# A change to a kernel

A Trainium2 kernel in raw Bass. Each change is traced through the code before it is run; then its result is given, and at the end why.

## The inputs

From the reference program:

~~~python
D_MODEL = 1024
BATCH = 1
SEQ = 256
DEPTH = 1
HEAD_DIM = 64
W_BR = D_MODEL // 2
N_BRANCH = 3
H_A = W_BR // HEAD_DIM
MOBA_BLOCK = 256
MOBA_TOPK = 3
MOBA_QCHUNK = 32
DIL_PAIRS = ((128, 1), (512, 4), (2048, 16))
N_DIL = len(DIL_PAIRS)
H_B = W_BR // HEAD_DIM
DIL_QCHUNK = 64
H_C = W_BR // HEAD_DIM
KV_C = 2
SWA_WINDOW = 128
N_BUCKETS = 32
REL_MAX_DIST = 2048
H_TOT = H_A + N_DIL * H_B + H_C
OFF_A = 0
OFF_B = H_A
OFF_C = H_A + N_DIL * H_B
EPS = 1e-6
NEG_INF = -1e30
SPLIT_SIZES = ([W_BR] * 4
               + [N_DIL * W_BR] * 3 + [W_BR]
               + [W_BR, KV_C * HEAD_DIM, KV_C * HEAD_DIM, W_BR]
               + [N_BRANCH * D_MODEL])
C_IN = int(sum(SPLIT_SIZES))
SPLIT_POINTS = [int(v) for v in np.cumsum(SPLIT_SIZES)[:-1]]
D_MIX = D_MODEL
ATTN_HEADS = (D_MIX // 2) // HEAD_DIM
ATTN_DIM = ATTN_HEADS * HEAD_DIM
CONV_DIM = D_MIX - ATTN_DIM
CONV_K = 3
IDX_HEADS = 8
IDX_DIM = 64
IDX_SCALE = (IDX_DIM ** -0.5) * (IDX_HEADS ** -0.5)
def setup_inputs(seed=0):
    out = dict(first_inputs(seed))
    for name, value in second_inputs(seed + 1).items():
        if name != "x":
            out[name + "_2"] = value
    return out
def setup_inputs(seed=0):
    import zlib
    import numpy as np
    out = dict(_drawn_inputs(seed))
    spreads = {}
    factors = {'ln_g': 3.984,
     'qk_g': 5.259,
     'sinks': 56.136,
     'norm1_g_2': 8.825,
     'q_norm_g_2': 64.0,
     'k_norm_g_2': 64.0,
     'kidx_norm_g_2': 48.888,
     'norm2_g_2': 8.0,
     'w_router_2': 3.931,
     'router_bias_2': 8.0,
     'w1_2': 3.971,
     'w3_2': 3.718,
     'w2_2': 3.7,
     'ws1_2': 3.541,
     'ws3_2': 3.36,
     'ws2_2': 3.353}
    for name, (base, spread) in spreads.items():
        noise = np.random.default_rng([zlib.crc32(name.encode()), seed]).standard_normal(out[name].shape)
        drawn = base * np.exp(spread * noise) if base else spread * noise
        out[name] = __import__('jax').numpy.asarray(drawn.astype(out[name].dtype))
    for name, factor in factors.items():
        out[name] = (out[name] * factor).astype(out[name].dtype)
    return out
~~~

## The kernel

This version passes the check below. Parts that the changes do not touch are left out, as marked.

~~~python
import math
import numpy as np
import concourse.bass as bass
from concourse import mybir
from contextlib import ExitStack
F32 = mybir.dt.float32
F32R = mybir.dt.float32r
I32 = mybir.dt.int32
ALU = mybir.AluOpType
ACT = mybir.ActivationFunctionType
AX = mybir.AxisListType
P = 128
TOK = 256
NT = TOK // P
DM = 1024
KT = DM // P
HD = 64
# ... lines 18 to 31 left out
CH = 512
# ... lines 33 to 36 left out
CHUNKS = (
# ... lines 38 to 67 left out
        for hf in range(2):
# ... lines 69 to 132 left out
        it = next((queue[k][0] for k in order if queue[k] and ready(queue[k][0]) <= now), None)
# ... lines 134 to 144 left out
        if it[0] in ("flip", "value"):
            us *= len(units_of(it[1]))
        if it[0] in ("score", "score_rest"):
# ... lines 148 to 150 left out
        if it[0] in ("turn", "turn_branch", "ada_out"):
# ... lines 152 to 162 left out
    for it in steps:
        if it[0] in SPLIT_OF and (SPLIT_OF[it[0]], it[1]) not in jobs:
            jobs.append((SPLIT_OF[it[0]], it[1]))
    s = []
    for it in steps:
        s.append(it)
        first = {("xmod", 0, 0, 1): 0, ("xlo", 0, 0, 1): 1, ("xmod", 0, 1, 0): 2, ("xlo", 0, 1, 0): 3}
        if it in first:
            s.append(("split",) + jobs[0] + (first[it],))
        if it in (("xsum", 1, 1), ("xlo", 1, 0, 1), ("value", 31)):
# ... lines 173 to 193 left out
def make_schedule():
    filled = first_block()
    s = [("start",), ("xsum", 0, 0), ("xscale", 0, 0), ("xsum", 0, 1), ("xturn", 0, 0), ("xmod", 0, 0, 0), ("xscale", 0, 1),
         ("xlo", 0, 0, 0), ("xmod", 0, 0, 1), ("xlo", 0, 0, 1), filled[0], ("xturn", 0, 1), ("xmod", 0, 1, 0), ("xlo", 0, 1, 0),
         ("xmod", 0, 1, 1), ("xlo", 0, 1, 1)] + filled[1:]
    def take(k):
        for _ in range(k):
            if groups:
                s.extend(groups.pop(0))
    s.insert(s.index(("half", "proj", len(CHUNKS) - 1, 1)) + 1, ("turn_merged", 0))
    s += [("half", "out1", 0, 0), ("turn_merged", 1), ("out1", 0, 0), ("out1", 0, 1), ("out1", 1, 0),
          ("xsum", 1, 0), ("xscale", 1, 0), ("half", "out1", 1, 1), ("xturn", 1, 0), ("xmod", 1, 0, 0), ("xlo", 1, 0, 0),
          ("out1", 1, 1), ("xsum", 1, 1), ("xmod", 1, 0, 1), ("xlo", 1, 0, 1), ("xscale", 1, 1), ("half", "proj2", 0, 0),
          ("xturn", 1, 1), ("xmod", 1, 1, 0), ("xlo", 1, 1, 0), ("xmod", 1, 1, 1), ("xlo", 1, 1, 1)]
    groups = [[("proj2", c, t)] for c in (0, 1, 2, 3, 5, 4, 6, 7) for t in range(NT)]
# ... lines 209 to 213 left out
    s.append(("turn2", 0))
# ... lines 215 to 221 left out
    s.append(("turn2", 1))
    for n in range(24, 32, 2):
        s += [("score", n), ("score", n + 1), ("score_rest", n), ("exp", n), ("score_rest", n + 1), ("exp", n + 1)]
        if n > 26:
            s += [("value", n - 4), ("value", n - 3)]
        if n > 24:
            s += [("flip", n - 2), ("flip", n - 1)]
        take(1)
    s += [("flip", 30), ("flip", 31)] + [("value", n) for n in range(28, 32)] + [("mix_conv",), ("turn_branch", 3)]
    s += [("out2", 0, 0), ("out2", 0, 1), ("out2", 1, 0), ("xsum", 2, 0), ("xscale", 2, 0), ("half", "out2", 1, 1),
          ("xturn", 2, 0), ("xmod", 2, 0, 0), ("xmod", 2, 0, 1), ("out2", 1, 1), ("xsum", 2, 1), ("route", 0), ("xscale", 2, 1),
          ("h2_turn", 0), ("xturn", 2, 1), ("xmod", 2, 1, 0), ("xmod", 2, 1, 1), ("route", 1), ("h2_turn", 1), ("router",)]
# ... lines 234 to 259 left out
RESULTS = [it[1:] if it[0] == "drain" else it for it in SCHEDULE if it[0] not in SPLIT_OF and it[0] not in ("branch", "half")]
HALVED = {it[1:] for it in SCHEDULE if it[0] == "half"}
FIRST_STEPS = {("out1", 1, 1): 6, ("out2", 1, 1): 6}
USE = {it: n for n, it in enumerate(BANKED)}
HEADS = [it[1] for it in SCHEDULE if it[0] == "score"]
UNITS = [(n, g) for n in HEADS for g in range(len(units_of(n)) if n < 24 else 1)]
UNIT = {ng: u for u, ng in enumerate(UNITS)}
N_BIAS = sum(n < 24 for n, _ in UNITS)
# ... lines 268 to 272 left out
for _it in SCHEDULE:
    if _it[0] == "turn":
        TURNS.append(_it)
    if _it[0] == "turn_branch":
# ... lines 277 to 279 left out
    if _it[0] == "xturn":
# ... lines 281 to 283 left out
    if _it[0] == "turn2":
        TURNS += [_it + (g, t) for g in TURNED_ROWS[_it[1]] for t in range(NT)]
TURN = {it: n for n, it in enumerate(TURNS)}
NORMED = [it for it in BANKED if (it[0] == "proj" and CHUNKS[it[1]][0] in ("q", "k", "kv"))
          or (it[0] == "proj2" and CHUNKS2[it[1]][0] in ("q2", "k2", "kiwi"))]
NTH_NORM = {it: n for n, it in enumerate(NORMED)}
GATED = [it for it in BANKED if it[0] == "proj" and CHUNKS[it[1]][0] == "silu"]
# ... lines 291 to 296 stand in the diff
N_LATE = 6
NV = 2 * N_EXP
NCOL = 4 * NT
MAX_WORK = N_EXP + TOK * 8 // (P + 1)
def build(nc, a, out):
    ctx = ExitStack()
    with ctx:
# ... lines 304 to 306 left out
        def S(name):
            if name not in sems:
                sems[name] = ctx.enter_context(nc.semaphore(name))
            return sems[name]
# ... lines 311 to 316 left out
        ones = sb("ones", [P, P])
# ... lines 318 to 320 left out
        g2 = sb("g2", [P, 3, HD])
# ... lines 322 to 325 left out
        mod = sb("mod_cols", [P, 4, KT])
# ... lines 327 to 331 left out
        qn = sb("qn", [P, 2, CH])
        attention = ExitStack()
        ring = sb("ring", [P, RING, 4096], F32, attention)
        w_parts = [sb(f"w_{z}", [P, KT, CH], F32R, attention) for z in ("hi", "lo")]
        a_parts = [sb(f"a_{z}", [P, KT, TOK], F32R, attention) for z in ("hi", "lo")]
        ada_acc = sb("ada_acc", [P, 2, CH], F32, attention)
        sq = sb("squares", [P, CH], F32, attention)
        L = sb("logits", [P, 2, 3, 386], F32, attention)
        PT = sb("probsT", [P, 2, 3, 384], F32, attention)
# ... lines 341 to 343 left out
        turned_x = [spare[:, 1152 + CH * r:1152 + CH * (r + 1)] for r in range(2)]
# ... lines 345 to 353 left out
        egate = sb("silu_gate", [P, CH], F32, first)
        gates = sb("branch_gates", [P, 2, CH], F32, first)
# ... lines 356 to 389 left out
        ranks = sb("ranks", [P, NT, NV], F32, routing)
# ... lines 391 to 433 left out
        bank = [ctx.enter_context(nc.psum_tensor(f"bank{i}", [P, 512], F32)) for i in range(8)]
        proj_b, score_b, flip_b, value_b, turn_b = bank[0:2], bank[2:4], bank[4:6], bank[6], bank[7]
        wide_b = [turn_b, score_b[0]]
        rows_b = [turn_b, value_b]
        acc_b, up_b, y_b = bank[0:4], bank[4:6], bank[6:8]
        hidden_b, turned_b = bank[4], bank[5]
# ... lines 440 to 485 left out
        def half_ready(eng, j, h):
            eng.wait_ge(S(f"ring_loaded_{j % RING}_{h}"), 16 * len(range(j % RING, j + 1, RING)))
# ... lines 488 to 491 left out
        def _(sp):
            d_rows = "(p k) n -> p k n"
            def load_half(j, h):
# ... lines 495 to 504 left out
                rows = slice(KT // 2 * h, KT // 2 * h + KT // 2)
                if kind in ("w_in", "w_in_2"):
                    _, c0, w, _ = {"w_in": CHUNKS, "w_in_2": CHUNKS2}[kind][arg[0]]
                    src = a[kind][0].rearrange(d_rows, k=KT)[:, rows, c0:c0 + w]
                    sp.dma_start(view(j, split_kind(kind, arg[0])[0])[:, rows, :], src).then_inc(done, 16)
# ... lines 510 to 512 left out
                elif kind in ("w_out", "w_out_2"):
                    src = a[kind][0].rearrange("(k p) n -> p k n", p=P)[:, rows, CH * arg[0]:CH * arg[0] + CH]
                    sp.dma_start(view(j, "k8")[:, rows, :], src).then_inc(done, 16)
# ... lines 516 to 623 left out
        def _(gp):
            gp.memset(half_neg[:, :], -0.5).then_inc(S("ones_set"), 1)
            gp.memset(ones[:, :], 1.0).then_inc(S("ones_set"), 1)
            gp.wait_ge(S("ones_set"), 2)
# ... lines 628 to 636 left out
            for it in RESULTS:
                if it[0] == "xsum":
                    inverse_root(2 + it[2], 1, DM, "x_squared", 2 * it[1] + it[2] + 1, "x_rstd")
                if it == ("xsum", 0, 1):
# ... lines 641 to 648 left out
                    for h in range(2):
                        gp.dma_start(qk_g[HD * h:HD * h + HD, :], a["qk_g"][0].rearrange("g d -> d g")).then_inc(small, 16)
                    gp.dma_start(sinks[:, :], a["sinks"].to_broadcast([P, 8])).then_inc(small, 16)
                    for i, name in enumerate(("q_norm_g_2", "k_norm_g_2", "kidx_norm_g_2")):
                        gp.dma_start(g2[:, i, :], a[name].to_broadcast([P, HD])).then_inc(small, 16)
# ... lines 654 to 663 left out
                if it[0] == "split" and it[1:] in POOL_PIECES:
                    _, name, arg, p = it
# ... lines 666 to 676 left out
                if it[0] == "router":
                    gp.wait_ge(S("consts_loaded"), 16)
                    gp.wait_ge(S("turned"), TURN["xturn", 2, 1, 1] + 1)
                    for t in range(NT):
                        gp.tensor_scalar(pcol[:, :, 4 * t + 2], consts[:, C_COL:C_COL + 1].to_broadcast([P, NV]),
                                         float(t * P), None, ALU.add).then_inc(S("token_columns"), 1)
# ... lines 683 to 719 left out
        def _(act):
# ... lines 721 to 727 left out
            def round_turned_x(m, t, q):
                act.wait_ge(S("turn_free"), TURN["xturn", m, t, q] + 1)
# ... lines 730 to 733 left out
            for it in RESULTS:
                if it[0] == "xsum":
                    _, m, t = it
# ... lines 737 to 743 left out
                if it[0] == "xmod" and it[1] == 2 and it[3] == 1:
                    t = it[2]
                    act.wait_ge(S("mod_ready"), 2)
                    act.wait_ge(S("turned"), TURN["xturn", 2, t, 1] + 1)
                    for b in range(4):
                        k = 4 + b
                        act.activation(xT[:, k, t * P:(t + 1) * P], score_b[0][:, b * P:(b + 1) * P], ACT.Identity,
                                       scale=mod[:, 3, k:k + 1], bias=mod[:, 2, k:k + 1]).then_inc(S("x_late"), 1)
                    act.wait_ge(S("x_late"), 4 * t + 4)
                    act.wait_ge(S("turn_free"), TURN["xturn", 2, t, 0] + 1)
# ... lines 754 to 757 left out
                if it[0] == "split":
                    _, name, arg, p = it
# ... lines 760 to 774 left out
                if it[0] in ("proj", "proj2"):
                    n = USE[it]
                    kind, _, w, dst = (CHUNKS if it[0] == "proj" else CHUNKS2)[it[1]]
                    ps = proj_b[n % 2]
                    if it in NTH_NORM:
# ... lines 780 to 784 left out
                        act.activation(sq[:, 0:w], ps[:, 0:w], ACT.Square).then_inc(S("squared"), 1)
# ... lines 786 to 788 left out
                        if kind in ("q", "k"):
                            act.activation(qn[:, m % 2, :], ps[:, :], ACT.Copy).then_inc(S("rows_copied"), 1)
                        elif kind == "kv":
                            act.activation(qn[:, m % 2, 256:384], ps[:, 0:128], ACT.Copy).then_inc(S("rows_copied"), 1)
                            act.activation(V[:, t, 2048:2176], ps[:, 128:256], ACT.Copy).then_inc(S("v_copied"), 1)
                        else:
# ... lines 795 to 797 left out
                            if kind == "kiwi":
                                act.activation(wi[:, t, :], ps[:, 64:72], ACT.Copy).then_inc(S("wi_ready"), 1)
# ... lines 800 to 805 left out
                    if kind in ("v", "v2", "xc"):
# ... lines 807 to 810 left out
                        act.activation(o, ps[:, :], ACT.Copy).then_inc(S(f"bank_free_{n % 2}"), 1)
                    if kind in ("silu", "gate"):
# ... lines 813 to 819 left out
                        else:
# ... lines 821 to 823 left out
                            act.activation(egate[:, :], ps[:, :], ACT.Tanh, scale=0.5).then_inc(S("gate_tanh"), 1)
                if it[0] == "turn":
                    k = TURN[it]
                    kind, _, _, dst = CHUNKS[it[1]]
# ... lines 828 to 886 left out
                if it[0] == "flip":
# ... lines 888 to 890 left out
                    for g in range(ng):
# ... lines 892 to 895 left out
                        act.activation(probsT_of(n)[:, g, :], flip_b[u % 2][:, 0:384], ACT.Copy).then_inc(S("probsT"), 1)
                if it[0] == "h2_turn":
                    t = it[1]
                    for q in range(2):
                        act.wait_ge(S("h2_turned"), 2 * t + q + 1)
                        act.activation(h2[:, t, q * CH:(q + 1) * CH], bank[2 * t + q][:, :], ACT.Copy).then_inc(S("h2_copied"), 1)
# ... lines 902 to 927 left out
            with act.Fori(0, -(-MAX_WORK // BODY)) as m4, act.If(n_work > m4 * BODY):
                for r in range(BODY):
                    i = m4 * BODY + r
                    with act.If(n_work > i):
# ... lines 932 to 940 left out
                        act.activation(hs[:, 0, :], hidden_b[:, 0:ED], ACT.Silu).then_inc(S("silu_done"), 1)
# ... lines 942 to 953 left out
        def _(dve):
# ... lines 955 to 963 left out
            for it in RESULTS:
                kind0 = it[0]
                if kind0 == "xscale":
                    _, m, t = it
# ... lines 968 to 971 left out
                    if t:
                        dve.wait_ge(S("turned"), TURN["xturn", m, 0, 1] + 1)
                    dve.wait_ge(S("x_rstd"), 2 * m + t + 1)
                    dve.tensor_scalar(xn, (x if m else G)[:, t, :], rstd[:, 2 + t, 0:1], None, ALU.mult).then_inc(S("x_scaled"), 1)
                if kind0 == "xmod" and (it[1], it[3]) != (2, 1):
                    _, m, t, q = it
# ... lines 978 to 981 left out
                    dve.wait_ge(S("turned"), TURN["xturn", m, t, q] + 1)
# ... lines 983 to 997 left out
                if kind0 == "xlo":
                    _, m, t, q = it
                    dve.wait_ge(S("a_hi"), 8 * m + 2 * t + q + 1)
                    sl = (slice(None), slice(4 * q, 4 * q + 4), slice(t * P, (t + 1) * P))
                    dve.tensor_tensor(a_parts[1][sl], turned_x[q].rearrange("p (b n) -> p b n", b=4),
                                      a_parts[0][sl].bitcast(F32), ALU.subtract).then_inc(S("a_lo"), 1)
# ... lines 1004 to 1018 left out
                if kind0 == "split" and it[1:] not in POOL_PIECES:
                    _, name, arg, p = it
# ... lines 1021 to 1040 left out
                if it == ("turn_branch", 3):
                    for t in range(NT):
                        dve.wait_ge(S("a_hi"), 14 + t + 1)
                        sl = (slice(None), slice(WK, 2 * WK), slice(t * P, (t + 1) * P))
                        dve.tensor_tensor(a_parts[1][sl], turn_b[:, :].rearrange("p (b n) -> p b n", b=4),
                                          a_parts[0][sl].bitcast(F32), ALU.subtract).then_inc(S("turn_free"), 1)
                if kind0 == "scale_rows":
                    m, t = NTH_NORM[it[1:]], it[3]
                    kind, _, _, dst = (CHUNKS if it[1] == "proj" else CHUNKS2)[it[2]]
# ... lines 1050 to 1069 left out
                if kind0 in ("proj", "proj2"):
                    n, t = USE[it], it[2]
                    kind, _, w, dst = (CHUNKS if kind0 == "proj" else CHUNKS2)[it[1]]
                    ps = proj_b[n % 2]
# ... lines 1074 to 1084 left out
                    elif kind == "qi":
                        dve.wait_ge(S("bank_full"), n + 1)
                        dve.tensor_copy(R[:, t, dst:dst + 8, :], ps[:, :].rearrange("p (h d) -> p h d", d=HD))\
                           .then_inc(free, 1)
                    elif kind == "gate":
                        pass
                    elif kind == "silu":
                        dve.wait_ge(S("gate_tanh"), NTH_GATE[it] + 1)
                        if dst == 2:
                            dve.wait_ge(S("turned"), TURN["turn_branch", 0, t] + 1)
                        dve.scalar_tensor_tensor(out=O[:, dst % 2, t, :], in0=egate[:, :], scalar=1.0, in1=ps[:, :],
                                                 op0=ALU.add, op1=ALU.mult).then_inc(free, 1)
                    else:
                        v = ps[:, :].rearrange("p (c n) -> p c n", c=2)
                        dve.wait_ge(S("bank_full"), n + 1)
                        if kind == "cg":
                            bank_taken(dve, USE["proj2", it[1] - 1, t])
# ... lines 1102 to 1105 left out
                        else:
                            bank_taken(dve, USE["proj2", it[1] - 1, t])
                            dve.wait_ge(S("late_loaded"), 16 * N_LATE)
                            dve.wait_ge(S("u_pad"), 1)
                            for c in range(2):
# ... lines 1111 to 1114 left out
                                elif t:
# ... lines 1116 to 1126 left out
                if kind0 == "branch":
                    _, i, hf, t = it
                    n = USE[it]
                    g0 = G[:, t, hf * CH:hf * CH + CH]
# ... lines 1131 to 1141 left out
                if kind0 == "out1":
                    _, hf, t = it
                    n = USE[it]
                    o = x[:, t, hf * CH:hf * CH + CH]
# ... lines 1146 to 1148 left out
                if kind0 == "out2":
                    _, hf, t = it
                    n = USE[it]
                    o = x[:, t, hf * CH:hf * CH + CH]
                    tmp = qn[:, n % 2, :]
                    dve.wait_ge(S("bank_full"), n + 1)
                    dve.tensor_tensor(tmp, proj_b[n % 2][:, :], gate_bc[:, 0, hf * CH:hf * CH + CH], ALU.mult)\
# ... lines 1156 to 1158 left out
                if kind0 == "ada":
                    _, c, k = it
# ... lines 1161 to 1173 left out
                if kind0 == "ada_out":
# ... lines 1175 to 1179 left out
                    if s in (2, 5):
                        o = gate_bc[:, s // 3, hf * CH:(hf + 1) * CH]
                        dve.tensor_tensor(o, o, turn_b[:, :], ALU.add).then_inc(S("turn_free"), 1)
# ... lines 1183 to 1189 stand in the diff
                    n = it[1]
                    i = HEADS.index(n)
                    ng = len(units_of(n)) if n < 24 else 1
                    sink = 1 if 16 <= n < 24 else 0
                    buf = logits_of(n)
                    for g in range(0 if kind0 == "score" else 2, min(2, ng) if kind0 == "score" else ng):
                        u = UNIT[n, g]
                        prior = prior_of(n)
                        if prior is not None and g == 0:
# ... lines 1199 to 1207 left out
                        ps = score_b[u % 2]
                        dve.tensor_tensor(buf[:, g, 0:P], ps[:, 0:P], add[0], ALU.add).then_inc(S("logits_half"), 1)
                        dve.tensor_tensor(buf[:, g, P + 1:3 * P + 1], ps[:, P:3 * P], add[1], ALU.add)\
# ... lines 1211 to 1225 left out
                if kind0 == "flip":
                    i = HEADS.index(it[1])
                    dve.wait_ge(S("probs"), 2 * i + 2)
                    if i >= 8:
                        dve.wait_ge(S("valued"), 2 * i - 14)
                    dve.reciprocal(rden[:, i % 8, :], den[:, i % 8, :]).then_inc(S("rden_ready"), 1)
                if kind0 == "value":
# ... lines 1233 to 1235 left out
                    for t in range(NT):
                        dve.wait_ge(S("value_product"), 2 * i + 2)
                        ps = value_of(n, t)
                        if n < 24:
                            o = O[:, n // 8 % 2, t, HD * (n % 8):HD * (n % 8) + HD]
                            if n % 8 == 0 and t == 0:
                                c = [k for k, ch in enumerate(CHUNKS) if ch[0] == "silu"][n // 8]
                                bank_taken(dve, USE["proj", c, 1])
                            dve.scalar_tensor_tensor(out=o, in0=ps, scalar=rden[:, i % 8, t:t + 1], in1=o,
                                                     op0=ALU.mult, op1=ALU.mult).then_inc(S("valued"), 1)
                        else:
                            o = O2[:, t, HD * (n - 24):HD * (n - 24) + HD]
                            dve.tensor_scalar(o, ps, rden[:, i % 8, t:t + 1], None, ALU.mult).then_inc(S("valued"), 1)
                if kind0 == "angles":
# ... lines 1250 to 1260 left out
                    c2 = float(np.float32(np.floor((2 * math.pi - c1) * 2 ** 20) / 2 ** 20))
# ... lines 1262 to 1271 left out
                if kind0 == "rope":
# ... lines 1273 to 1275 left out
                    dve.wait_ge(S("normed"), NTH_NORM["proj2", (1, 3)[it[1]], 1] + 1)
                    if it[1] == 0:
                        for t in range(NT):
                            bank_taken(dve, USE["proj2", 0, t])
# ... lines 1280 to 1321 left out
                if kind0 == "router":
                    dve.wait_ge(S("router_product"), NT)
                    z = value_b[:, 0:NT * N_EXP].rearrange("p (t e) -> p t e", t=NT)
                    dve.tensor_scalar(rarg[:, 0], z, 0.0, None, ALU.min).then_inc(S("router_args"), 1)
# ... lines 1326 to 1352 left out
                    for t in range(NT):
                        chain(dve.tensor_tensor(ranks[:, t, :], y_b[0][:, NV * t:NV * t + NV],
                                                consts[:, C_THR_ROW:C_THR_ROW + NV], ALU.subtract))
                        chain(dve.tensor_tensor(ranks[:, t, :], ranks[:, t, :], taken[:, t, :], ALU.mult))
                        dve.tensor_scalar(ranks[:, t, :], ranks[:, t, :], -FAR, None, ALU.add)\
                           .then_inc(S("ranks_ready"), 1)
                    dve.wait_ge(S("places_counted"), 1)
                    chain(dve.tensor_copy(place[:, :], y_b[1][:, 0:1]))
# ... lines 1361 to 1365 left out
                    for t in range(NT):
# ... lines 1367 to 1370 left out
                        chain(dve.tensor_copy(pcol[:, :, 4 * t + 3], ranks[:, t, :]))
                    dve.wait_ge(S("ranks_turned"), 1)
                    dve.tensor_copy(prow[:, :], y_b[0][:, 0:TOK]).then_inc(S("rows_turned"), 1)
                    dve.wait_ge(S("list_product"), 1)
                    dve.tensor_copy(work[0:1, 1:1 + 2 * NV], y_b[1][0:1, 0:2 * NV]).then_inc(S("work_ready"), 1)
                    dve.tensor_copy(work[0:1, 0:1], y_b[1][0:1, 2 * NV:2 * NV + 1]).then_inc(S("work_ready"), 1)
            def take_tokens(i, r):
                dve.wait_ge(S("tokens_product"), i + 1)
                dve.tensor_reduce(gcol[:, r, :], hidden_b[:, 0:2], AX.X, ALU.add).then_inc(S("gates_ready"), 1)
                dve.tensor_copy(tok[:, r, :], hidden_b[:, 2:3]).then_inc(S("tokens_ready"), 1)
            def rest_of_rows(i):
                for q in range(2):
                    dve.wait_ge(S(f"x_hi_ready_{q}"), i + 1)
                    sl = slice(4 * q, 4 * q + 4)
                    dve.tensor_tensor(xe_lo[:, sl, :], y_b[q][:, :].rearrange("p (b n) -> p b n", b=4),
# ... lines 1386 to 1405 left out
            with dve.Fori(0, -(-MAX_WORK // BODY)) as m4, dve.If(n_work > m4 * BODY):
                for r in range(BODY):
                    i = m4 * BODY + r
                    with dve.If(n_work > i):
# ... lines 1410 to 1417 left out
                        dve.tensor_tensor(he, hs[:, 0, :], hidden_b[:, ED:2 * ED], ALU.mult).then_inc(S("h_done"), 1)
                        rest_of_rows(i + 1)
                        dve.wait_ge(S("h_hi_ready"), i + 1)
                        dve.tensor_tensor(h_lo[:, :, :], turned_b[:, 0:ED].rearrange("p (f n) -> p f n", f=FT),
# ... lines 1422 to 1425 left out
                        for hf in range(2):
                            dve.wait_ge(S(f"y_hi_{hf}"), i + 1)
                            c = slice(hf * CH, (hf + 1) * CH)
                            dve.scalar_tensor_tensor(out=y_lo[:, c], in0=y_b[hf][:, :], scalar=gcol[:, r, 0:1],
# ... lines 1430 to 1432 left out
            for t in range(NT):
                for hf in range(2):
                    tmp = qn[:, hf, :]
                    o = x[:, t, hf * CH:hf * CH + CH]
                    dve.tensor_tensor(tmp, acc_b[2 * t + hf][:, :], gate_bc[:, 1, hf * CH:hf * CH + CH], ALU.mult)\
# ... lines 1438 to 1441 left out
        def _(pe):
# ... lines 1443 to 1447 left out
                if k >= 1 and (n == 0 or k >= 2):
                    pe.wait_ge(S("turn_free"), k if n == 0 else k - 1)
            def use_bank(n):
# ... lines 1451 to 1461 stand in the diff
                    for q in range(2):
                        wide_bank(TURN[it + (q,)], 2 * t + q)
                        for b in range(4):
# ... lines 1465 to 1471 left out
                if kind0 in SPLIT_OF or kind0 == "half":
                    first_half, it = kind0 == "half", it[1:] if kind0 == "half" else it
# ... lines 1474 to 1476 left out
                    m = SPLITS.index((name, arg))
                    kind, w = split_kind(name, arg)
                    begins = first_half or it not in HALVED
# ... lines 1480 to 1485 stand in the diff
                        if kind0 == "out2":
                            pe.wait_ge(S("a_lo"), 10)
                            pe.wait_ge(S("turn_free"), TURN["turn_branch", 3, 1] + 1)
                    conv = kind0 == "proj2" and CHUNKS2[arg][0] in ("xc", "cg", "bg")
                    for q in range(2 if conv else 1):
                        ct = 2 * t + q
                        for k in ks:
                            if (name, arg) in (SPLITS[0], ("w_in_2", 0)) and k % 4 == 0:
                                pe.wait_ge(S("a_lo"), (0 if kind0 == "proj" else 4) + 2 * t + k // 4 + 1)
                            if t == 0 and q == 0 and k % 2 == 0:
                                low_part_ready(pe, m, k // 2)
                            for z, (za, zw) in enumerate(PASSES):
                                start, stop = (k == 0 and z == 0), (k == KT - 1 and z == 2)
                                if conv:
# ... lines 1500 to 1507 stand in the diff
                        mm.then_inc(S("bank_full"), 1)
                    if first_half:
                        continue
# ... lines 1511 to 1516 stand in the diff
                        job_ready(pe, j)
                        pe.wait_ge(S("turn_free"), TURN["turn_branch", i, 1] + 1)
                    wv = view(j, "k4")
                    for k in range(WK):
                        mm = pe.matmul(ps[:, :], OT[:, k, t * P:(t + 1) * P], wv[:, k, hf * CH:hf * CH + CH],
                                       start=(k == 0), stop=(k == WK - 1))
                    mm.then_inc(S("bank_full"), 1)
                if kind0 == "turn":
                    _, c, t = it
                    k = TURN[it]
                    m = NTH_NORM["proj", c, t]
# ... lines 1528 to 1530 left out
                    for b in range(nb):
                        mm = pe.transpose(turn_b[:, b * P:(b + 1) * P], qn[:, m % 2, b * P:(b + 1) * P], ident)
                    mm.then_inc(S("turned"), 1)
                if kind0 == "turn_branch":
# ... lines 1535 to 1540 stand in the diff
                            mm = pe.transpose(turn_b[:, b * P:(b + 1) * P], src, ident)
                        mm.then_inc(S("turned"), 1)
                if kind0 == "turn_merged":
                    t = it[1]
# ... lines 1545 to 1549 left out
                            k = 4 * q + b
                            mm = pe.transpose(wide_b[q][:, b * P:(b + 1) * P], G[:, t, k * P:(k + 1) * P], ident)
                        mm.then_inc(S("turned"), 1)
                if kind0 == "turn2":
# ... lines 1554 to 1559 stand in the diff
                                mm = pe.transpose(rows_b[t][:, b * P:(b + 1) * P],
                                                  R[:, t, r0:r0 + 2, :].rearrange("p h d -> p (h d)"), ident)
                            mm.then_inc(S("turned"), 1)
                if kind0 == "ada_out":
                    c = it[1]
                    s, hf = c // 2, c % 2
                    pe.wait_ge(S("ada_summed"), c + 1)
                    turn_bank(TURN[it])
                    acc = ada_acc[:, c % 2, :]
                    if s in (2, 5):
# ... lines 1570 to 1576 stand in the diff
                    n = it[1]
                    ng = len(units_of(n)) if n < 24 else 1
                    for g in range(0 if kind0 == "score" else 2, min(2, ng) if kind0 == "score" else ng):
                        u = UNIT[n, g]
                        if u >= 2:
                            pe.wait_ge(S("logits"), u - 1)
                        if n < 24:
                            qp, kp, half, _, _ = units_of(n)[g]
                            q, kk = qT[HD * half:HD * half + HD, qp, :], kT[HD * half:HD * half + HD, kp, :]
# ... lines 1586 to 1588 left out
                        else:
                            h = n - 24
                            half = h % 2
                            q, kk = T2[HD * half:HD * half + HD, h // 2, :], T2[HD * half:HD * half + HD, 4 + h // 2, :]
                            if h == 0:
                                pe.wait_ge(S("relu_done"), 8)
                                pe.wait_ge(S("turn_free"), TURN["turn2", 1, 1, 1] + 1)
                        ps = score_b[u % 2]
                        pe.matmul(ps[:, 0:P], q[:, 0:P], kk[:, 0:P], start=True, stop=True)
                        pe.matmul(ps[:, P:3 * P], q[:, P:2 * P], kk, start=True, stop=True).then_inc(S("scored"), 1)
                if kind0 == "index":
                    h = it[1]
                    half = h % 2
                    if h == 0:
                        pe.wait_ge(S("turn_free"), TURN["turn2", 0, 3, 1] + 1)
# ... lines 1604 to 1606 left out
                    q, kk = T2[HD * half:HD * half + HD, 8 + h // 2, :], T2[HD * half:HD * half + HD, 12, :]
                    ps = score_b[h % 2]
                    pe.matmul(ps[:, 0:P], q[:, 0:P], kk[:, 0:P], start=True, stop=True)
                    pe.matmul(ps[:, P:3 * P], q[:, P:2 * P], kk, start=True, stop=True).then_inc(S("index_product"), 1)
                if kind0 == "flip":
                    n = it[1]
                    i = HEADS.index(n)
# ... lines 1614 to 1619 stand in the diff
                            mm = pe.transpose(flip_b[u % 2][:, b * P:(b + 1) * P], logits_of(n)[:, g, lo:lo + P], ident)
                        mm.then_inc(S("flipped"), 1)
                if kind0 == "value":
                    n = it[1]
                    i = HEADS.index(n)
                    ng = len(units_of(n)) if n < 24 else 1
                    pe.wait_ge(S("probsT"), UNIT[n, ng - 1] + 1)
                    if n in (0, 8, 16):
                        c = {0: 2, 8: 12, 16: 15}[n]
                        bank_taken(pe, USE["proj", c, 1])
                    if n == 0:
                        pe.wait_ge(S("rel_ready"), 1)
                    if n == 24:
                        bank_taken(pe, USE["proj2", 4, 1])
                    if i >= 1:
                        pe.wait_ge(S("valued"), 2 * i if n < 25 else 2 * i - 2)
                    if n == 25:
                        pe.wait_ge(S("turn_free"), TURN["turn2", 1, 1, 1] + 1)
                    for t in range(NT):
                        o = value_of(n, t)
                        parts = [(g, kb) for g in range(ng) for kb in range(t + 1)]
                        for z, (g, kb) in enumerate(parts):
                            v = V[:, kb, units_of(n)[g][3]:units_of(n)[g][3] + HD] if n < 24 \
                                else V2[:, kb, HD * (n - 24):HD * (n - 24) + HD]
                            lo = 0 if t == 0 else P + P * kb
                            mm = pe.matmul(o, probsT_of(n)[:, g, lo:lo + P], v, start=(z == 0), stop=(z == len(parts) - 1))
# ... lines 1646 to 1651 stand in the diff
                        mm = pe.matmul(value_b[:, N_EXP * t:N_EXP * t + N_EXP], xT[:, k, t * P:(t + 1) * P], w_router[:, k, :],
                                       start=(k == 0), stop=(k == KT - 1))
                    mm.then_inc(S("router_product"), 1)
                if kind0 == "h2_turn":
                    t = it[1]
                    for q in range(2):
                        if t == 0:
                            bank_taken(pe, USE["out2", 1, q])
# ... lines 1660 to 1669 left out
            def down(w2, f, first_of_all):
                for t in range(NT):
                    for hf in range(2):
                        mm = pe.matmul(acc_b[2 * t + hf][:, :], hT[:, f, t * P:(t + 1) * P], w2[:, f, hf * CH:hf * CH + CH],
                                       start=first_of_all, stop=False, skip_group_check=True)
# ... lines 1675 to 1685 stand in the diff
            pe.matmul(y_b[0][:, NV:2 * NV], tri, taken[:, 1, :], start=False, stop=True)
            for t in range(NT):
                mm = pe.matmul(y_b[0][:, 2 * NV:2 * NV + 1], taken[:, t, :], ones[:, 0:1], start=(t == 0), stop=(t == 1))
# ... lines 1689 to 1693 left out
            pe.matmul(y_b[1][:, 0:1], tri, used[:, :], start=True, stop=True).then_inc(S("places_counted"), 1)
            up(wv, 0, 1, range(2, 6))
            pe.wait_ge(S("ranks_ready"), NT)
            for t in range(NT):
                mm = pe.transpose(y_b[0][:, t * P:(t + 1) * P], ranks[:, t, :], ident)
            mm.then_inc(S("ranks_turned"), 1)
            pe.wait_ge(S("order_ready"), 1)
            pe.matmul(y_b[1][0:1, 0:NV], consts[:, C_EXP:C_EXP + 1], order[:, :], start=True, stop=True)
            pe.matmul(y_b[1][0:1, NV:2 * NV], consts[:, C_COL:C_COL + 1], order[:, :], start=True, stop=True)
            pe.matmul(y_b[1][0:1, 2 * NV:2 * NV + 1], used[:, :], ones[:, 0:1], start=True, stop=True)\
              .then_inc(S("list_product"), 1)
            def find_tokens(i, r):
                pe.wait_ge(S("pick_ready"), NT * i + NT)
                for t in range(NT):
                    mm = pe.matmul(hidden_b[:, 0:4], pick[:, r % 2, t, :], col4[:, r, 4 * t:4 * t + 4],
                                   start=(t == 0), stop=(t == 1))
                mm.then_inc(S("tokens_product"), 1)
            def turn_rows(r, loads):
                pe.wait_ge(S(f"rows_gathered_{r}"), 16 * loads)
                for q in range(2):
                    for b in range(4):
                        k = 4 * q + b
                        mm = pe.transpose(y_b[q][:, b * P:(b + 1) * P], xg[:, r % 2, k * P:(k + 1) * P], ident)
                    mm.then_inc(S(f"rows_turned_in_{q}"), 1)
            def scatter(hf, n):
                pe.wait_ge(S(f"y_lo_{hf}"), n)
                for t in range(NT):
                    for part in (y_hi, y_lo):
                        mm = pe.matmul(acc_b[2 * t + hf][:, :], put[:, t * P:(t + 1) * P],
                                       part[:, hf * CH:hf * CH + CH], start=False, stop=False, skip_group_check=True)
                return mm
            DOWN_PASSES = [(f, 0, z) for f in range(FT) for z in range(2)] + [(f, 1, 0) for f in range(FT)]
            def expert_block(i, r, nxt_loads):
                nxt = (r + 1) % BODY
                pe.wait_ge(S("tokens_ready"), i + 2)
                for k in range(KT):
# ... lines 1730 to 1732 left out
                    for n, (zx, zw) in enumerate(PASSES):
                        mm = pe.matmul(hidden_b[:, :], (xe_hi, xe_lo)[zx][:, k, :],
                                       (up_hi, up_lo)[zw][:, r % 2, k].rearrange("p m n -> p (m n)"),
# ... lines 1736 to 1746 left out
                for f in range(FT):
                    mm = pe.transpose(turned_b[:, f * P:(f + 1) * P], he[:, f:ED:FT], ident)
# ... lines 1749 to 1754 left out
                for hf in range(2):
                    pe.wait_ge(S(f"x_lo_ready_{hf}"), i + 2)
                    for n, (f, zh, zw) in enumerate(DOWN_PASSES):
                        if hf == 0 and n == 2 * FT:
                            pe.wait_ge(S("h_lo_ready"), i + 1)
                        mm = pe.matmul(y_b[hf][:, :], (h_hi, h_lo)[zh][:, f, :],
                                       (down_hi, down_lo)[zw][:, f, hf * CH:hf * CH + CH],
                                       start=(n == 0), stop=(n == len(DOWN_PASSES) - 1))
                    mm.then_inc(S(f"down_{hf}"), 1)
            up(wv, 0, 1, range(6, KT))
# ... lines 1765 to 1770 stand in the diff
            job_ready(pe, j)
            pe.wait_ge(S("h2_copied"), 2 * NT)
            pe.wait_ge(S("work_ready"), 2)
# ... lines 1774 to 1782 left out
            expert_block(0, 0, 1)
            with pe.Fori(0, -(-(MAX_WORK - 1) // BODY)) as m4, pe.If(n_work > m4 * BODY + 1):
                for b in range(BODY):
# ... lines 1786 to 1791 stand in the diff
            mm.then_inc(S("block_done"), 1)
            pe.matmul(y_b[0][0:1, 0:1], ones[:, 0:1], ones[:, 0:1], start=True, stop=True).then_inc(S("experts_summed"), 1)
def rel_bucket(dist):
    dist = np.maximum(dist, 0)
# ... lines 1796 to 1825 left out
def kernel(**inputs):
# ... lines 1827 to 1832 left out
    for name, value in given.items():
        v = np.ascontiguousarray(value)
# ... lines 1835 to 1840 left out
~~~

## The check

Each version is built for the chip and then run in the instruction-level simulator with its race detector on. The run must end, and the outputs must be finite and agree with the reference within bounds. A version can fail by a data race, a semaphore race, a deadlock, NaN or inf, wrong values, a read of memory that it has not written, or a refusal by the build. The simulator fills memory that was never written with NaN and refuses most reads of bytes that still belong to an earlier tile.

## Change 1, to the kernel above

~~~diff
--- before.py
+++ after.py
@@ -291,6 +291,10 @@
 NTH_GATE = {it: n for n, it in enumerate(GATED)}
 SIGMOIDS = [it for it in BANKED if it[0] == "proj" and CHUNKS[it[1]][0] == "gate"]
 BRANCHED = [it for it in BANKED if it[0] == "branch"]
+KEEP_BUSY = {("start",): 16, ("half", "proj", 0, 0): 9, ("half", "proj", 0, 1): 4, ("proj", 0, 0): 9, ("flip", 15, 2): 5,
+             ("turn_branch", 2): 6, ("xturn", 1, 0): 4, ("xturn", 1, 1): 15, ("proj2", 0, 0): 4, ("turn2", 0, 3, 0): 7,
+             ("turn2", 1): 10, ("value", 31): 8, ("turn_branch", 3, 1): 17, ("out2", 0, 0): 4, ("route", 0): 4,
+             ("route", 1): 5, ("ranks",): 7, ("tokens", 0): 5, ("last_put",): 22}
 BODY = 4
 UP, DOWN = 2 * KT * ED, FT * DM
 N_SMALL = 15
@@ -1183,7 +1187,7 @@
                     else:
                         m = {0: 0, 1: 1, 3: 2, 4: 3}[s]
                         rows = slice(HD * hf, HD * hf + HD)
-                        dve.scalar_tensor_tensor(out=mod[rows, m, :], in0=turn_b[rows, 0:KT], scalar=float(s in (1, 4)),
+                        dve.scalar_tensor_tensor(out=mod[rows, m, :], in0=turn_b[rows, 0:CH:HD], scalar=float(s in (1, 4)),
                                                  in1=b_ada[rows, s, :], op0=ALU.add, op1=ALU.add)\
                            .then_inc(S("turn_free"), 1)
                 if kind0 in ("score", "score_rest"):
@@ -1451,11 +1455,21 @@
                 if n >= 2:
                     bank_taken(pe, n - 2)
                 return proj_b[n % 2]
+            begun = 0
+            def keep_busy(it, ps=None):
+                count = KEEP_BUSY.get(it, 0)
+                if count and ps is None:
+                    ps = use_bank(begun)
+                for _ in range(count):
+                    pe.matmul(ps[:, 0:P], ones[:, :], ones[:, :], start=True, stop=True)
             for it in SCHEDULE:
                 kind0 = it[0]
                 if kind0 == "start":
+                    pe.wait_ge(S("ones_set"), 2)
+                    keep_busy(it)
                     pe.wait_ge(S("consts_loaded"), 16)
-                    pe.wait_ge(S("ones_set"), 2)
+                elif kind0 != "route":
+                    keep_busy(it)
                 if kind0 == "xturn":
                     _, m, t = it
                     pe.wait_ge(S("x_scaled"), 2 * m + t + 1)
@@ -1480,6 +1494,7 @@
                     cut = FIRST_STEPS.get(it, KT // 2)
                     ks = range(KT) if it not in HALVED else range(cut) if first_half else range(cut, KT)
                     ps = use_bank(n) if begins else proj_b[n % 2]
+                    begun = n + 1
                     if kind0 == "out1" and arg == 0:
                         pe.wait_ge(S("turn_free"), TURN["turn_merged", t, 1] + 1)
                     if begins and t == 0 and arg == 0:
@@ -1500,8 +1515,9 @@
                                     mm = pe.matmul(ps[:, q * TOK:(q + 1) * TOK], w_parts[zw][:, k, ct * P:(ct + 1) * P],
                                                    a_parts[za][:, k, :], start=start, stop=stop)
                                 else:
-                                    mm = pe.matmul(ps[:, 0:w], a_parts[za][:, k, t * P:(t + 1) * P],
-                                                   w_parts[zw][:, k, 0:w], start=start, stop=stop)
+                                    wide = max(w, 3 * HD)
+                                    mm = pe.matmul(ps[:, 0:wide], a_parts[za][:, k, t * P:(t + 1) * P],
+                                                   w_parts[zw][:, k, 0:wide], start=start, stop=stop)
                             if t == 1 and q == int(conv) and k % 2 and k < KT - 1:
                                 mm.then_inc(S("w_used"), 1)
                     if not first_half:
@@ -1511,6 +1527,7 @@
                 if kind0 == "branch":
                     n = USE[it]
                     ps = use_bank(n)
+                    begun = n + 1
                     _, i, hf, t = it
                     j = JOB["w_branch", i]
                     if hf == 0 and t == 0:
@@ -1535,6 +1552,7 @@
                     i = it[1]
                     pe.wait_ge(S("valued"), 2 * (8 * i + 8))
                     for t in range(NT):
+                        keep_busy(it + (t,))
                         turn_bank(TURN[it + (t,)])
                         for b in range(4):
                             src = O[:, i % 2, t, b * P:(b + 1) * P] if i < 3 else O2[:, t, b * P:(b + 1) * P]
@@ -1554,6 +1572,7 @@
                     pe.wait_ge(S("rows_ready"), NT * (it[1] + 1))
                     for z, g in enumerate(TURNED_ROWS[it[1]]):
                         for t in range(NT):
+                            keep_busy(it + (g, t))
                             wide_bank(TURN[it + (g, t)], 2 * z + t)
                             for b in range(4 if g < 3 else 1):
                                 r0 = 8 * g + 2 * b
@@ -1570,7 +1589,7 @@
                         mm = pe.matmul(turn_b[:, :], ones[:, :], acc, start=True, stop=True)
                     else:
                         for k in range(KT):
-                            mm = pe.matmul(turn_b[HD * hf:HD * hf + HD, k:k + 1], acc[:, k:CH:KT], ones[:, 0:1],
+                            mm = pe.matmul(turn_b[HD * hf:HD * hf + HD, HD * k:HD * k + HD], acc[:, k:CH:KT], ones[:, 0:HD],
                                            start=True, stop=True)
                     mm.then_inc(S("turned"), 1)
                 if kind0 in ("score", "score_rest"):
@@ -1614,6 +1633,7 @@
                     for g in range(len(units_of(n)) if n < 24 else 1):
                         u = UNIT[n, g]
                         pe.wait_ge(S("probs"), 2 * i + 2)
+                        keep_busy(it + (g,))
                         if u >= 2:
                             pe.wait_ge(S("probsT"), u - 1)
                         for b, lo in enumerate((0, P + 1, 2 * P + 1)):
@@ -1646,6 +1666,8 @@
                         mm.then_inc(S("value_product"), 1)
                 if kind0 == "route":
                     t = it[1]
+                    pe.wait_ge(S("probsT"), len(UNITS))
+                    keep_busy(it, flip_b[1])
                     pe.wait_ge(S("turn_free"), TURN["xturn", 2, t, 1] + 1)
                     pe.wait_ge(S("late_loaded"), 16 * N_LATE)
                     for k in range(KT):
@@ -1675,11 +1697,11 @@
                 return mm
             j = JOB["shared_up",]
             job_ready(pe, j)
-            pe.wait_ge(S("probsT"), len(UNITS))
             wv = view(j, "up")
             up(wv, 0, 0, range(0, 6))
+            pe.wait_ge(S("valued"), 64)
+            keep_busy(("ranks",), flip_b[1])
             pe.wait_ge(S("taken_ready"), 2)
-            pe.wait_ge(S("valued"), 64)
             tri = consts[:, C_TRI:C_TRI + P]
             pe.matmul(y_b[0][:, 0:NV], tri, taken[:, 0, :], start=True, stop=True)
             pe.matmul(y_b[0][:, NV:2 * NV], ones[:, :], taken[:, 0, :], start=True, stop=False)
@@ -1765,6 +1787,7 @@
             up(wv, 1, 0, range(KT))
             up(wv, 1, 1, range(0, 5))
             pe.wait_ge(S("shared_h_0"), 1)
+            keep_busy(("tokens", 0), hidden_b)
             find_tokens(0, 0)
             up(wv, 1, 1, range(5, KT))
             j = JOB["shared_down",]
@@ -1786,6 +1809,7 @@
                     i = m4 * BODY + (b + 1)
                     with pe.If(n_work > i):
                         expert_block(i, (b + 1) % BODY, m4 + 1 + (b + 2) // BODY)
+            keep_busy(("last_put",), turned_b)
             pe.wait_ge(S("put_ready"), n_work)
             for hf in range(2):
                 mm = scatter(hf, n_work)
~~~

### Trace

1. Hunks in order.
- `KEEP_BUSY` maps steps to counts of dummy matmuls.
- The DVE `mod` read moves from `turn_b[rows, 0:KT]` to `turn_b[rows, 0:CH:HD]`.
- `begun` and `keep_busy` are new: a bank from `use_bank(begun)`, then `ones` × `ones` into `ps[:, 0:P]`. At "start" the `ones_set` wait comes before them.
- `begun = n + 1` is set in the projection/half branch.
- A narrow projection widens to 192 columns.
- `begun = n + 1` is set in "branch".
- `keep_busy` calls enter `turn_branch`, `turn2` and `flip`.
- `ada_out` writes 64 columns per k.
- `route` waits `probsT` and fills `flip_b[1]`.
- The rank section moves its `valued` wait up and fills `flip_b[1]`.
- Tokens fill `hidden_b`; the last put fills `turned_b`.

2. `ada_out` and its reader. For k=0 the output is `turn_b[64hf:64hf+64, 0:64]`, for k=3 columns 192:256, for k=7 columns 448:512. The stationary `acc[:, k:CH:KT]` has 64 columns and the moving `ones[:, 0:HD]` has 64, so the output is [64, 64] and all its columns are equal. `0:CH:HD` reads columns 0, 64, ..., 448, which is eight values, the width of `mod[rows, m, :]`. Each matmul has start=True and nothing accumulates across k. The whole write is 2 KiB, one bank. Values are unchanged.

3. Dummy operands. `ones` is [128,128] and set by Pool; `pe.wait_ge(S("ones_set"), 2)` now comes before the first dummy. `consts_loaded` is still waited before later steps. The output is 512 bytes of one bank, legal for TensorE, and sums of 128 are finite. At "start", `begun` is 0, so `proj_b[0]` is taken without a wait. The first real group there opens with start=True, so no dummy value enters it.

4. Widening. `kiwi` reads `ps[:, 64:72]`, so its width appears to be 72. Now columns 72:192 of `w_parts` are read as well. Are they written? `w_parts` is CH=512 wide and earlier full chunks (q, v) filled those columns; their matmuls waited for those splits through `low_part_ready`. A later split overwrites after `w_used` or, for its last piece, after `bank_full`, both raised by matmuls at t=1. The extra PSUM columns are finite and no printed reader takes them. The exact widths in `CHUNKS` are left out.

5. `route`. The `probsT` wait to `len(UNITS)` needs ACT's flip copies. ACT reaches flips 30 and 31 before the route steps, and PE issued those transposes earlier. `flip_b[1]` is bank 5 and its last reader is that copy, so the dummy finds it free. The wait formerly before `up` is covered by this earlier one on the same PE stream.

6. Ranks. `up(wv, 0, 0, range(0, 6))` is followed by dummies in bank 5. Is an open group there? The body of `up` is left out. The later wait on `shared_h_0` before `find_tokens` reuses `hidden_b` (bank 4) suggests that first index 0 means bank 4, which leaves bank 5 unopened. `valued` 64 is reached by 32 heads with two increments each, all before this point.

7. Tokens and last put. `hidden_b` is filled after `shared_h_0`, the same guard that covers the `find_tokens` write directly behind it. `turned_b` was last read by DVE for `h_lo`; PE waited for `h_lo_ready` at `n == 2 * FT` in every block, so the bank is free after the loop.

8. The running bank. Question: can `use_bank(begun)` wait for a drain that needs PE work still ahead? With one half open the numbers work. After `("half", "out1", 1, 1)` with number n, `begun` is n+1, and `xturn 1 0` waits for the drain of n-1, `out1 1 0`, issued already. After `("half", "proj2", 0, 0)`, `xturn 1 1` waits for `out1 1 1`, also issued. The half stays safe in the other bank.

9. The first chunk is different. `KEEP_BUSY` names `("half", "proj", 0, 0)`, `("half", "proj", 0, 1)`, then `("proj", 0, 0)`, and its other keys follow schedule order where that is printed. `first_block` is partly left out, so the exact order is inferred. A first half for t=1 may be meant to run before the second half of t=0, while the second half of the weights is arriving.

10. Run in that order, taking USE 0 and 1 for `("proj", 0, 0)` and `("proj", 0, 1)`:
- `half 0 0`: `begun` 0, nine dummies in bank 0, then k=0..3 with start=True at k=0, and `begun` becomes 1.
- `half 0 1`: `use_bank(1)`, n<2, no wait, four dummies in bank 1, then k=0..3, and `begun` becomes 2.
- `("proj", 0, 0)`: the top-of-loop `keep_busy(it)` has count 9 and `ps is None`, so it calls `use_bank(2)`, which runs `bank_taken(pe, 0)`.

Item 0's bank is released only by consumers that wait on `bank_full`, and PE increments `bank_full` only in the non-first-half pass of that same item, behind this wait. Both projection banks hold partial groups, so no third one exists. PE stops, and ACT and DVE wait for `bank_full`.

11. Could something close this? The printed body of `use_bank` has no exception for an open pair, and `begun` is set without asking whether a group is finished. Only a schedule that puts `("proj", 0, 0)` before `("half", "proj", 0, 1)` escapes: then `begun` is 1 and there is no wait. The body of `bank_taken` is not printed.

12. Weighing. The `ada` columns, widened weights and late dummies close. The remaining hazard is the dummy step ahead of `("proj", 0, 0)`, which under the inferred order waits for its own group's drain. It would be met near the start on every run. The forecast is a hang, with real doubt because the first block's order is not printed.

Verdict before the run: it deadlocks (chance of passing: 43 in 100).

### Result

The version passed the check.

## Why change 1 passed

A near version failed with a data race:

~~~text
PsumBankConflict: PSUM bank conflict (core 0): PE WRITE(bank6) and the earlier DVE READ(bank6) both use PSUM bank 6, partitions 0-31, and nothing orders them: the earlier instruction is DVE instruction #789 and engine PE is only synchronized with DVE instructions through #788.
Prior Instruction I-4643 : DVE TensorScalarPtr wait:S[router_product]>=2 out=[dt.float32@rarg_set:[[256, 128], [1, 128]]] in=[dt.float32@bank6_set:[[512, 128], [1, 128]], 0] op0=AluOpType.min reverse0=False op1=AluOpType.bypass reverse1=False apply_transpose=False is_tensor_scalar_addr=False is_scalar_tensor_tensor=False is_tensor_tensor_scan=False negate_second_output=False  update:S[router_args]++1
[cut]
~~~

From that version to this one:

~~~diff
--- before.py
+++ after.py
@@ -1701,5 +1701,5 @@
             up(wv, 0, 0, range(0, 6))
             pe.wait_ge(S("valued"), 64)
-            keep_busy(("ranks",), y_b[0])
+            keep_busy(("ranks",), flip_b[1])
             pe.wait_ge(S("taken_ready"), 2)
             tri = consts[:, C_TRI:C_TRI + P]
~~~

The easiest place to break was the fill before the rank matmuls. It runs after `pe.wait_ge(S("valued"), 64)` and before `pe.wait_ge(S("taken_ready"), 2)`. At that point DVE may still be reading the router product from `value_b`, which is `bank[6]`, the same bank as `y_b[0]`.

The near version called `keep_busy(("ranks",), y_b[0])`. Its message names the earlier DVE read, I-4643, a min gated by `router_product` >= 2. That is `dve.tensor_scalar(rarg[:, 0], z, 0.0, None, ALU.min)`, instruction #789, while PE is ordered only through #788. The `valued` count covers the value products, not this later read.

This version calls `keep_busy(("ranks",), flip_b[1])`, which is `bank[5]`. Its last flip reader is an ACT copy that raises `probsT`, and PE has already passed `pe.wait_ge(S("probsT"), len(UNITS))` in `route`. The later rank write to `y_b[0]` stays behind `taken_ready`.

The deciding rule is in the message and in the PSUM page of the Trainium skill: accesses by two engines to one bank and quadrant need an order. That `up` has no group open in bank 5 at this point is likely, since its body is not printed.

On a chip. No chip run of this version is shown, and a pass in the simulator leaves that open.

The trace in hindsight. Steps 9 and 10 went wrong, and step 11 rested on them: its "only" takes the `USE` numbers of step 10 for granted. Step 9 took the order `("half", "proj", 0, 0)`, `("half", "proj", 0, 1)`, `("proj", 0, 0)` from the key order of `KEEP_BUSY`, and step 10 built a certain wait in `use_bank(2)` on it. A dict looked up by key fixes no schedule order.

The run shows that this hang does not occur. Which part of the premise fails, the order, the assumed `USE` numbers or the assumed wait in `bank_taken`, the printed lines do not show. They supported only a conditional suspicion: `make_schedule` puts `filled[0]` before `("xturn", 0, 1)` and leaves the rest to `first_block`. Step 12 should have given it less weight than the places that could be traced.

Step 6 closed bank 5 fairly but never visited the neighbour: `value_b` and `y_b[0]` are one bank, and the router read of `z` stands between `valued` and `taken_ready`. That makes the choice of `flip_b[1]` the risky decision. Steps 2 and 8 hold on recount.

To carry over. When filler matmuls are placed ahead of a wait, list every name of the target PSUM bank and find the wait that covers its last reader on another engine. Do not read execution order from the key order of a lookup table.
